# A change to a kernel

A Trainium2 kernel in Tile. Each change is traced through the code before it is run; then its result is given, and at the end why.

## The inputs

From the reference program:

~~~python
D_MODEL = 1024
BATCH = 1
SEQ = 2048
DEPTH = 1
DEC_BATCH = 1
DEC_SEQ = 64
PAST_LEN = 4096
CHUNK = 64
Q_BLOCK = 128
H_A = 4
DK_A = 64
DV_A = 2 * DK_A
W_A = H_A * DV_A
H_B = 4
DK_B = 128
DV_B = 128
W_B = H_B * DV_B
QK_A = H_A * 2 * DK_A
QK_B = H_B * DK_B
W_IN = 2 * QK_A + 2 * W_A + 2 * QK_B + 2 * W_B + 2 * D_MODEL
EPS = 1e-6
kernel_name = "hybrid_diffattn_retention_stream_step"
_drawn_inputs = setup_inputs
def setup_inputs(seed: int = 0) -> dict:
    key = jax.random.key(seed)
    ks = jax.random.split(key, 20)
    f32 = jnp.float32
    nrm = lambda k, shape: jax.random.normal(k, shape, f32)
    return {
        "x_prompt": nrm(ks[0], (BATCH, SEQ, D_MODEL)),
        "x_sample": nrm(ks[1], (DEC_BATCH, DEC_SEQ, D_MODEL)),
        "cache_k_diff": nrm(ks[2], (DEPTH, DEC_BATCH, PAST_LEN, H_A, 2, DK_A)),
        "cache_v_diff": nrm(ks[3], (DEPTH, DEC_BATCH, PAST_LEN, H_A, DV_A)),
        "state_ret": nrm(ks[4], (DEPTH, DEC_BATCH, H_B, DK_B, DV_B)),
        "norm_g": 1.0 + 0.02 * nrm(ks[5], (DEPTH, D_MODEL)),
        "w_in": nrm(ks[6], (DEPTH, D_MODEL, W_IN)) * D_MODEL ** -0.5,
        "b_gate": 0.01 * nrm(ks[7], (DEPTH, 2, D_MODEL)),
        "qn_g": 1.0 + 0.02 * nrm(ks[8], (DEPTH, DK_A)),
        "kn_g": 1.0 + 0.02 * nrm(ks[9], (DEPTH, DK_A)),
        "lam_q1": 0.1 * nrm(ks[10], (DEPTH, DK_A)),
        "lam_k1": 0.1 * nrm(ks[11], (DEPTH, DK_A)),
        "lam_q2": 0.1 * nrm(ks[12], (DEPTH, DK_A)),
        "lam_k2": 0.1 * nrm(ks[13], (DEPTH, DK_A)),
        "subln_g": 1.0 + 0.02 * nrm(ks[14], (DEPTH, DV_A)),
        "w_o_diff": nrm(ks[15], (DEPTH, W_A, D_MODEL)) * W_A ** -0.5,
        "w_o_ret": nrm(ks[16], (DEPTH, W_B, D_MODEL)) * W_B ** -0.5,
        "w_out": nrm(ks[17], (DEPTH, D_MODEL, D_MODEL)) * D_MODEL ** -0.5,
    }
def setup_inputs(seed=0):
    import zlib
    import numpy as np
    out = dict(_drawn_inputs(seed))
    spreads = {}
    factors = {'b_gate': 8.0, 'qn_g': 8.0, 'lam_q1': 8.0, 'lam_q2': 3.18, 'subln_g': 8.0}
    for name, (base, spread) in spreads.items():
        noise = np.random.default_rng([zlib.crc32(name.encode()), seed]).standard_normal(out[name].shape)
        drawn = base * np.exp(spread * noise) if base else spread * noise
        out[name] = __import__('jax').numpy.asarray(drawn.astype(out[name].dtype))
    for name, factor in factors.items():
        out[name] = (out[name] * factor).astype(out[name].dtype)
    return out
~~~

## The kernel

This version passes the check below. Parts that the changes do not touch are left out, as marked.

~~~python
from contextlib import ExitStack
import numpy as np
import concourse.bass as bass
import concourse.tile as tile
from concourse import mybir
F32 = mybir.dt.float32
F32R = mybir.dt.float32r
F16 = mybir.dt.float16
AF = mybir.ActivationFunctionType
ALU = mybir.AluOpType
AX = mybir.AxisListType
PSUM = bass.MemoryType.PSUM
T = 2048
NS = 64
TT = T + NS
D = 1024
KC = 8
PAST = 4096
EPS = 1e-6
SLOPES = [2.0 ** -2, 2.0 ** -4, 2.0 ** -6, 2.0 ** -8]
GAMMA = [1.0 - 2.0 ** (-5.0 - h) for h in range(4)]
KB_SCALE = 128.0 ** -0.5
GW = 264
FARW = 1920
NEAR0 = 384
ROWS = 8
BUFS = {"raw": 2, "sq": 1, "thi": 2, "tlo": 2, "ev": 2, "q": 2, "K": 4, "V": 4, "ath": 2, "atl": 2,
        "ws": 4, "w": 12, "r_o": 1, "r_sq": 1, "r_y": 1, "state": 2,
        "mm": 2, "s": 2, "at": 2, "pv": 1, "tp": 1,
        "oz": 9, "og": 17, "gt": 6, "m": 18, "xt": 2, "yt": 2}
LAT = 250.0
DMA_LAT = 2600.0
QUANT = 6
XFLY = 5
class Res:
    def __init__(self, n):
        self.free = [0.0] * n
class Task:
    def __init__(self, gen, prio, seq):
        self.gen, self.prio, self.seq, self.wake = gen, prio, seq, 0.0
class Hybrid:
    def __init__(self, tc, ins, outs):
        self.tc = tc
        self.nc = tc.nc
        self.i = ins
        self.o = outs
        self.pe = self.act = self.dve = self.pool = self.dma = 0.0
        self.tasks = []
        self.seq = 0
        self.res = {k: Res(n) for k, n in BUFS.items()}
        self.res["row"] = Res(ROWS)
        self.live = {"z": 0, "w": 0, "r": 0}
        self.done = set()
    def spawn(self, gen, prio, zone=None):
        if zone:
            gen = self.counted(gen, zone)
            self.live[zone] += 1
        self.seq += 1
        self.tasks.append(Task(gen, prio, self.seq))
    def counted(self, gen, zone):
        yield from gen
        self.live[zone] -= 1
    def loop(self):
        while self.tasks:
            self.tasks.sort(key=lambda t: (t.prio, t.seq))
            best = None
            for t in self.tasks:
                if t.wake() if callable(t.wake) else t.wake <= self.pe:
                    best = t
                    break
            if best is None:
                self.pe = min(t.wake for t in self.tasks if not callable(t.wake))
                continue
# ... lines 74 to 78 left out
    def take(self, tag, k=1):
        r = self.res[tag]
        if len(r.free) < k:
            yield lambda: len(r.free) >= k
        r.free.sort()
        t = r.free[k - 1]
        del r.free[:k]
        if t > self.pe:
            yield t
    def has(self, *tags):
        return all(self.res[t].free for t in tags)
    def give(self, tag, t, k=1):
        self.res[tag].free += [t] * k
    def P(self, cycles):
        self.pe += cycles / 2.4 + 2.5
        return self.pe + LAT
    def A(self, n, ready=0.0, extra=0.0):
        self.act = max(self.act, ready) + 0.9 * n + 60 + extra
        return self.act + LAT
    def V(self, n, ready=0.0, rate=1.05):
        self.dve = max(self.dve, ready) + rate * n + 65
        return self.dve + LAT
    def G(self, n, ready=0.0):
        self.pool = max(self.pool, ready) + 2.4 * n + 100
        return self.pool + LAT
    def ld(self, dst, src, nbytes=0):
        self.nc.sync.dma_start(dst, src)
        self.dma = max(self.dma, self.pe) + nbytes / 300.0
        return self.dma + DMA_LAT
    st = ld
    def psum(self, tag):
        return self.pp.tile([128, 512], F32, tag=tag, name=tag, bufs=BUFS[tag])
    def sb(self, pool, shape, tag, name=None, dt=F32):
        return pool.tile(shape, dt, tag=tag, name=name or tag, bufs=BUFS.get(tag) or ROWS)
    def row(self, name="row"):
        return self.ap.tile([128, 1024], F32, tag="row", name=name, bufs=ROWS)
# ... lines 115 to 129 left out
    def consts(self):
        nc, i = self.nc, self.i
        cp = self.cp
        def c(name, shape, dt=F32):
            return cp.tile(shape, dt, tag=name, name=name)
        yield 2000
        self.ones = c("ones", [128, 128])
        nc.vector.memset(self.ones, 1.0 / 128.0)
        self.epst = c("epst", [128, 1])
        nc.vector.memset(self.epst, EPS)
        self.fold = c("fold", [128, 64])
        self.ld(self.fold, i["c_fold"])
        self.rzeta = c("rzeta", [128, 8])
        self.ld(self.rzeta, i["c_rzeta"])
        self.qscale = c("qscale", [128, 8])
        for h in range(4):
            nc.vector.memset(self.qscale[:, 2 * h:2 * h + 2], 0.125 / SLOPES[h])
        self.gq = c("gq", [128, 1])
        qn = i["qn_g"].rearrange("o d -> d o")
        self.ld(self.gq[0:64, :], qn)
        self.ld(self.gq[64:128, :], qn)
        self.gk = c("gk", [128, 64])
        self.ld(self.gk, i["kn_g"][0].partition_broadcast(128))
        self.bg = c("bg", [128, 2, 8])
        self.ld(self.bg, i["b_gate"][0].rearrange("a (c p) -> p a c", p=128))
        self.gsub = c("gsub", [128, 1])
        self.ld(self.gsub, i["subln_g"].rearrange("o d -> d o"))
        nc.vector.tensor_scalar_mul(self.gsub, self.gsub, 0.8)
        lam4 = self.row("lam4")[:, :256].rearrange("p (a d) -> p a d", a=4)
        for j, n in enumerate(["lam_q1", "lam_k1", "lam_q2", "lam_k2"]):
            self.ld(lam4[:, j, :], i[n][0].partition_broadcast(128))
        ls = c("ls", [128, 2])
        lj = self.row("lj")[:, :64]
        for j in range(2):
            nc.vector.tensor_tensor_reduce(
                out=lj, in0=lam4[:, 2 * j, :], in1=lam4[:, 2 * j + 1, :], scale=1.0,
                scalar=0.0, op0=ALU.mult, op1=ALU.add, accum_out=ls[:, j:j + 1])
        le = c("le", [128, 2])
        nc.scalar.activation(le, ls, AF.Exp)
        lam = c("lam", [128, 1])
        nc.vector.tensor_sub(lam, le[:, 0:1], le[:, 1:2])
        nc.vector.tensor_scalar_add(lam, lam, 0.2)
        self.nlam = c("nlam", [128, 1])
        nc.vector.tensor_scalar_mul(self.nlam, lam, -1.0)
        self.lsam = c("lsam", [128, 1])
        nc.vector.memset(self.lsam[0:64, :], 1.0)
        nc.vector.tensor_copy(self.lsam[64:128, :], self.nlam[64:128, :])
    def rsqrt_small(self, ms, n, ready, mul=None):
        nc = self.nc
        sp = self.sp
        r = ms.shape[0]
        y = sp.tile([128, 8], F32, tag="sm_y", name="sm_y")[:r, :n]
        t = sp.tile([128, 8], F32, tag="sm_t", name="sm_t")[:r, :n]
        nc.scalar.activation(y, ms, AF.Ln)
        nc.scalar.activation(y, y, AF.Exp, scale=-0.5)
        self.A(n, ready)
        yield self.A(n)
        nc.vector.tensor_mul(t, y, y)
        nc.vector.tensor_mul(t, t, ms)
        nc.vector.tensor_scalar(t, t, -0.5, 1.5, op0=ALU.mult, op1=ALU.add)
        if mul is not None:
            nc.vector.tensor_mul(y, y, mul)
            self.V(n)
        nc.vector.tensor_mul(y, y, t)
        for _ in range(4):
            self.tr = self.V(n, self.act)
        return y
    def xtiles(self, half):
        i = self.i
        t = [(i["x_prompt"][0, 1024 * half + 128 * j:1024 * half + 128 * j + 128, :], 128,
              j // 4, (j % 4) * 128) for j in range(8)]
        if half == 0:
            t.append((i["x_sample"][0], 64, 1, 512))
        return t
    def x_alloc(self, seg):
        xp = self.xp
        n = (512, 576)[seg]
        self.xh[seg] = xp.tile([128, KC, n], F32R, tag=f"xh{seg}", name=f"xh{seg}")
        self.xl[seg] = xp.tile([128, KC, n], F32R, tag=f"xl{seg}", name=f"xl{seg}")
    def x_prep(self, half):
        nc = self.nc
        self.xq = []
        self.xfly = 0
        yield from self.take("row", 2)
        gn = self.row("gn")
        jk = self.row("xjk")
        self.ld(gn, self.i["norm_g"][0].partition_broadcast(128), 1 << 19)
        tiles = self.xtiles(half)
        left = [len(tiles)]
        for j, (src, r, seg, col) in enumerate(tiles):
            yield lambda: self.xfly < XFLY
            self.xfly += 1
            yield from self.take("row")
            xt = self.row("xt")[:r]
            self.xq.append(None)
            self.spawn(self.x_norm(j, xt, jk, gn, self.ld(xt, src, 4096 * r), r, seg, col, left), 1, "w")
        yield lambda: left[0] == 0
        self.give("row", self.pool + LAT, 2)
    def x_norm(self, j, xt, jk, gn, t, r, seg, col, left):
        nc = self.nc
        yield t
        ss = self.sp.tile([128, 1], F32, tag="x_ss", name="x_ss")[:r]
        nc.scalar.activation(jk[:r], xt, AF.Square, accum_out=ss)
        yield self.A(1024, self.pe, 100)
        nc.vector.tensor_scalar(ss, ss, 1.0 / D, EPS, op0=ALU.mult, op1=ALU.add)
        t = self.V(1, self.act)
        yield t
        rs = yield from self.rsqrt_small(ss, 1, t)
        t = self.tr
        yield t
        nc.vector.tensor_scalar_mul(xt, xt, rs)
        t = self.V(512, t)
        yield t
        nc.gpsimd.tensor_mul(xt, xt, gn[:r])
        self.xq[j] = (xt, self.G(1024, t), r, seg, col)
        left[0] -= 1
    def x_tile(self, j):
        nc = self.nc
        yield lambda: len(self.xq) > j and self.xq[j] is not None
        xt, t, r, seg, col = self.xq[j]
        yield t
        for q in range(2):
            tag = "tp" if q == 0 else "pv"
            yield from self.take(tag)
            tp = self.psum(tag)
            for c in range(4):
                nc.tensor.transpose(tp[:, c * r:(c + 1) * r],
                                    xt[:, (4 * q + c) * 128:(4 * q + c + 1) * 128],
                                    self.ident[:r, :r])
                t = self.P(256)
            pv = tp[:, :4 * r].rearrange("p (c t) -> p c t", c=4)
            hi = self.xh[seg][:, 4 * q:4 * q + 4, col:col + r]
            lo = self.xl[seg][:, 4 * q:4 * q + 4, col:col + r]
            nc.scalar.copy(hi, pv)
            nc.vector.tensor_sub(lo, pv, hi.bitcast(F32))
            t2 = self.V(4 * r, self.A(4 * r, t))
            self.give(tag, t2)
        self.give("row", t)
        self.xfly -= 1
        self.xt_ready.append(t2)
    def x_tiles(self, n):
        for j in range(n):
            if j == 0 or j == 4:
                yield lambda: self.seg_free[j // 4] is not None
                yield self.seg_free[j // 4]
                self.seg_free[j // 4] = None
                self.x_alloc(j // 4)
            yield from self.x_tile(j)
    def w_prep(self, c0):
        nc = self.nc
        for q in range(4):
            yield from self.take("ws")
            st = self.sb(self.wp, [128, 2, 256], "ws")
            t = self.ld(st, self.i["w_in"][0, 256 * q:256 * q + 256, c0:c0 + 256]
                        .rearrange("(c p) n -> p c n", p=128), 1 << 18)
            yield from self.take("w", 2)
            if t > self.pe:
                yield t
            h = self.sb(self.wp, [128, 2, 256], "w", "wh", F32R)
            l = self.sb(self.wp, [128, 2, 256], "w", "wl", F32R)
            nc.scalar.copy(h, st)
            t = self.A(512, self.pe)
            if self.wn < 4:
# ... lines 293 to 295 left out
            else:
                nc.gpsimd.tensor_sub(l, st, h.bitcast(F32))
                t = self.G(512, t)
            self.wn += 1
            self.give("ws", t)
            self.wq.append((h, l, t))
    def w_loader(self):
        self.wn = 0
        for half in range(2):
            for c0 in self.order[half]:
                yield from self.w_prep(c0)
    def w_unit(self, us, c):
        if len(us) <= c // 2:
            yield lambda: len(self.wq) > 0
            us.append(self.wq.pop(0))
        u = us[c // 2]
        if u[2] > self.pe:
            yield u[2]
        return u[0][:, c % 2], u[1][:, c % 2]
    def mm_group(self, ps, n, us, wsl, x, wfirst, last):
        nc = self.nc
        seg, xsl = x
        for c in range(KC):
            a, b = yield from self.w_unit(us, c)
            a, b = a[:, wsl], b[:, wsl]
            xh, xl = self.xh[seg][:, c, xsl], self.xl[seg][:, c, xsl]
            ops = ((a, xh), (a, xl), (b, xh)) if wfirst else ((xh, a), (xh, b), (xl, a))
            for i, (p, q) in enumerate(ops):
                nc.tensor.matmul(ps, p, q, start=c == 0 and i == 0, stop=c == KC - 1 and i == 2)
                self.P(n)
            if c % 2:
                if last:
                    self.give("w", self.pe + LAT, 2)
                if c < KC - 1:
                    yield self.pe
    def natural(self, half, fin, fresh=False):
        us = []
        tiles = self.xtiles(half)
        for j, (src, r, seg, col) in enumerate(tiles):
            if fresh:
                yield lambda: len(self.xt_ready) > j
                yield self.xt_ready[j]
            yield from self.take("mm")
            ps = self.psum("mm")[:r, :256]
            yield from self.mm_group(ps, 256, us, slice(0, 256), (seg, slice(col, col + r)), False,
                                     j == len(tiles) - 1)
            t0 = 1024 * half + 128 * j if j < 8 else T
            self.spawn(fin(ps, r, t0, self.pe + LAT), 0, "w")
            yield self.pe
    def fin_qk(self, which, g):
        nc = self.nc
        ep = self.ep
        def fin(ps, r, t0, t):
            yield from self.take("raw")
            yield from self.take("sq")
            raw = self.sb(ep, [128, 256], "raw")[:r]
            sq = self.sb(ep, [128, 256], "sq")[:r]
            ms = self.sp.tile([128, 8], F32, tag="ms", name="ms")[:r, :4]
            nc.scalar.copy(raw, ps)
            nc.scalar.activation(sq, ps, AF.Square)
            self.A(256, t)
            t = self.A(256, t)
            self.give("mm", t)
            yield t
            nc.vector.tensor_reduce(ms, sq.rearrange("p (g d) -> p g d", d=64),
                                    axis=AX.X, op=ALU.add)
            nc.vector.tensor_scalar(ms, ms, 1.0 / 64, EPS, op0=ALU.mult, op1=ALU.add)
            t = self.V(256, t)
            self.give("sq", t)
            t = self.V(4)
            yield t
            qs = self.qscale[:r, 4 * g:4 * g + 4] if which == "q" else None
            rs = yield from self.rsqrt_small(ms, 4, t, qs)
            raw3 = raw.rearrange("p (g d) -> p g d", d=64)
            nc.vector.tensor_mul(raw3, raw3, rs.unsqueeze(2).to_broadcast([r, 4, 64]))
            t = self.V(256)
            ts = 0
            if which == "k":
                nc.vector.tensor_mul(raw3, raw3,
                                     self.gk[:r].unsqueeze(1).to_broadcast([r, 4, 64]))
                t = self.V(256)
                yield t
# ... lines 378 to 382 left out
            yield t
            yield from self.take("tp")
            tp = self.psum("tp")
            for h in range(2):
                nc.tensor.transpose(tp[:, h * r:(h + 1) * r], raw[:, h * 128:(h + 1) * 128],
                                    self.ident[:r, :r])
                t = self.P(256)
            self.give("raw", max(t, ts))
            yield from self.take("thi")
            yield from self.take("tlo")
            hi = self.sb(ep, [128, 256], "thi", dt=F32R)[:, :2 * r]
            lo = self.sb(ep, [128, 256], "tlo", dt=F32R)[:, :2 * r]
            pt = tp[:, :2 * r]
            if which == "q":
                nc.scalar.activation(hi, pt, AF.Identity, scale=self.gq)
                nc.vector.scalar_tensor_tensor(out=lo, in0=pt, scalar=self.gq, in1=hi.bitcast(F32),
                                               op0=ALU.mult, op1=ALU.subtract)
                dst = self.qT
            else:
                nc.scalar.copy(hi, pt)
                nc.vector.tensor_sub(lo, pt, hi.bitcast(F32))
                dst = self.kT
            t1 = self.A(256, t, 90)
            t2 = self.V(256, t1)
            self.give("tp", t2)
            for d, s, tag, w in zip(dst, (hi, lo), ("thi", "tlo"), (t1, t2)):
                if w > self.pe:
                    yield w
# ... lines 411 to 413 left out
    def fin_va(self, g):
        nc = self.nc
        ep = self.ep
        def fin(ps, r, t0, t):
# ... lines 418 to 420 left out
            raw = self.sb(ep, [128, 256], "raw")[:r]
            hi = self.sb(ep, [128, 256], "thi", dt=F32R)[:r]
            lo = self.sb(ep, [128, 256], "tlo", dt=F32R)[:r]
            nc.scalar.copy(hi, ps)
            t1 = self.A(256, t)
            nc.scalar.copy(raw, ps)
            t2 = self.A(256, t)
            nc.vector.tensor_sub(lo, ps, hi.bitcast(F32))
            t3 = self.V(256, t1)
            self.give("mm", max(t2, t3))
            if t0 < T:
                dst = self.o["v_prompt"][0, 0, t0:t0 + r, 2 * g:2 * g + 2]
# ... lines 433 to 435 left out
            gsl = slice(256 * g, 256 * g + 256)
            self.give("thi", self.st(self.vN[0][t0:t0 + r, gsl], hi.bitcast(F32), 1 << 17))
            yield t2
            td = self.st(dst.rearrange("t h e -> t (h e)"), raw, 1 << 17)
            if t0 == T:
                td = self.st(self.vsN[:, gsl], raw, 1 << 16)
            self.give("raw", td)
            yield t3
            self.give("tlo", self.st(self.vN[1][t0:t0 + r, gsl], lo.bitcast(F32), 1 << 17))
        return fin
    def fin_vb(self, g):
        nc = self.nc
        ep = self.ep
        def fin(ps, r, t0, t):
            yield from self.take("raw")
            raw = self.sb(ep, [128, 256], "raw")[:r]
            nc.scalar.copy(raw, ps)
            t = self.A(256, t)
            self.give("mm", t)
            yield t
            self.give("raw", self.st(self.vbN[t0:t0 + r, 256 * g:256 * g + 256], raw, 1 << 17))
        return fin
    def transposed(self, half, dst, d0, scale=None, grouped=True, final=False):
        us = []
        groups = [(0, 0, 512), (1, 0, 256), (1, 256, 320)] if half == 0 else [(0, 0, 512), (1, 0, 512)]
        for ct in range(2):
            for k, (seg, col, n) in enumerate(groups):
                yield from self.take("mm")
                ps = self.psum("mm")[:, :n]
                last = ct == 1 and k == len(groups) - 1
                yield from self.mm_group(ps, n, us, slice(128 * ct, 128 * ct + 128),
                                         (seg, slice(col, col + n)), True, last)
                t0 = 1024 * half + 512 * seg + col
                self.spawn(self.fin_t(ps, n, dst[d0 + ct], t0, scale, grouped, self.pe + LAT), 0, "w")
                if final and ct == 1 and (k == 0 or last):
                    self.seg_free[seg] = self.pe + LAT
                yield self.pe
    def fin_t(self, ps, n, dst, t0, scale, grouped, t):
        nc = self.nc
        yield from self.take("ev")
        ev = self.sb(self.ep, [128, 512], "ev")[:, :n]
        if scale is None:
            nc.scalar.copy(ev, ps)
        else:
            nc.scalar.mul(ev, ps, scale)
        t = self.A(n, t)
        self.give("mm", t)
        yield t
        self.give("ev", self.put(dst, ev, t0, n, grouped))
# ... lines 485 to 499 left out
    def rms_t(self, ps, n, gain, t, tag, tmp=None):
        nc = self.nc
        if tmp is None:
            for k in ("r_o", "r_sq", "r_y"):
                yield from self.take(k)
            tmp = [self.sb(self.tp_, [128, 256], k)[:, :n] for k in ("r_o", "r_sq", "r_y")]
            own = True
        else:
            own = False
        o, sq, y = tmp
        nc.scalar.activation(sq, ps, AF.Square)
        t1 = self.A(n, t)
        nc.scalar.copy(o, ps)
        t2 = self.A(n, t)
        self.give(tag, t2)
        yield t1
        yield from self.take("tp")
        mb = self.psum("tp")[:, :n]
        nc.tensor.matmul(mb, self.ones, sq, start=True, stop=True)
        t = self.P(4 * n)
        yield t
# ... lines 521 to 547 left out
    def attn_tables(self):
        ap = self.ap
        self.dfar = ap.tile([128, FARW], F16, tag="dfar", name="dfar", bufs=1)
        self.ld(self.dfar, self.i["c_dfar"], 1 << 19)
        self.dnear = ap.tile([128, 512], F32, tag="dnear", name="dnear", bufs=1)
        self.ld(self.dnear, self.i["c_dnear"], 1 << 18)
# ... lines 554 to 563 left out
                k = self.sb(ap, [128, 1024], "K", dt=F32R)
# ... lines 565 to 572 left out
                v = self.sb(ap, [128, 8, 128], "V", dt=F32R)
# ... lines 574 to 577 left out
    def load_q(self, h, p):
        t0 = 256 * p
        yield from self.take("q")
        q = self.sb(self.ap, [128, 3, 256], "q", dt=F32R)
        qh = self.qT[0][h, :, t0:t0 + 256].rearrange("(c d) t -> d c t", c=2)
        self.ld(q[0:64, 0:2].bitcast(F32), qh, 1 << 17)
        self.ld(q[64:128, 0:2].bitcast(F32), qh, 1 << 17)
        t = self.ld(q[:, 2].bitcast(F32), self.qT[1][h, :, t0:t0 + 256], 1 << 17)
        self.qs.append((q, t))
    def q_loader(self, half):
        for h in range(4):
            yield from self.head_in(half, h)
            for p in range(4 * half, 4 * half + 4):
                yield from self.load_q(h, p)
    def head_in(self, half, h):
        k = f"kqv{h // 2}{half}"
        yield lambda: k in self.done
        yield self.marks[k] + 9000
    def h_loader(self, half):
        for h in range(4):
            yield from self.head_in(half, h)
            yield from self.load_head(half, h)
    def chunks(self, nk):
        n = nk // 128
        if n <= 4:
            return [(0, nk)]
        if n > 8:
            m = [(0, 512), (512, 512)]
            return m + [(1024 + a, b) for a, b in self.chunks(nk - 1024)]
        last = 4 if n != 5 else 3
        return [(0, nk - 128 * last), (nk - 128 * last, 128 * last)]
# ... lines 609 to 622 left out
    def qk_block(self, h, p, b, ks, q, pair):
        nc = self.nc
        sp = self.sp
# ... lines 626 to 630 left out
        for c in range(2):
            yield from self.take("row", nu)
            units = [self.row() for _ in range(nu)]
            accs = sp.tile([128, 8], F32, tag="a_acc", name="a_acc")
# ... lines 635 to 657 left out
            if len(ch) > 1:
                mx = sp.tile([128, 1], F32, tag="a_mx", name="a_mx")
# ... lines 660 to 666 left out
    def softmax(self, st, nk, b, pair):
        nc = self.nc
        sp = self.sp
        ls = []
        rows = []
        for units, mx, t in st:
            us = [u[:, :min(1024, nk - 1024 * k)] for k, u in enumerate(units)]
            rows.append(us)
            lp = sp.tile([128, 2], F32, tag="a_lp", name="a_lp")
# ... lines 676 to 682 left out
        w = sp.tile([128, 2], F32, tag="a_w", name="a_w")
        for c in range(2):
            lsum = ls[c][:, 0:1]
            if len(rows[0]) > 1:
                lsum = sp.tile([128, 1], F32, tag="a_ls", name="a_ls")
# ... lines 688 to 706 left out
    def at_pv(self, h, p, vs, tv, pair, last_pair):
# ... lines 708 to 713 left out
        pv = self.psum("pv")[:, :256]
        nkt = 2 * p + 2
        done = [0.0]
        def mms(segs, ah, al, t2):
            if t2 > self.pe:
                yield t2
# ... lines 720 to 771 left out
    def sample_attn(self):
        nc = self.nc
        ap, sp = self.ap, self.sp
# ... lines 775 to 781 left out
        for h in range(4):
# ... lines 783 to 795 left out
            tail = sp.tile([128, 64], F32, tag="s_tail", name="s_tail", bufs=2)
            accs = sp.tile([128, 16], F32, tag="s_acc", name="s_acc")
# ... lines 798 to 855 left out
            mx = sp.tile([128, 9], F32, tag="s_mx", name="s_mx")
# ... lines 857 to 862 left out
            lp = sp.tile([128, 16], F32, tag="s_lp", name="s_lp")
# ... lines 864 to 888 left out
                kn = self.sb(self.ap, [128, 4, 128], "K", "kn")
# ... lines 890 to 895 left out
                vc = self.sb(self.ap, [128, 4, 128], "V", "vc")
# ... lines 897 to 903 left out
    def sample_pv(self, h, units, tail, te, lp, oall):
        nc = self.nc
        ap, sp = self.ap, self.sp
        yield te[-1]
        w = sp.tile([128, 1], F32, tag="s_w", name="s_w")
# ... lines 909 to 911 left out
        for _ in range(3):
            tw = self.V(9)
        yield from self.take("pv")
        pv = self.psum("pv")[:, :128]
        done = [0.0]
        def mms(m, nt, r, a, tag, t):
            yield lambda: len(self.vcs) > 0
            vc, t2 = self.vcs.pop(0)
            yield max(t, t2)
            for k in range(nt):
                nc.tensor.matmul(pv, a[:r, 128 * k:128 * k + 128], vc[:r, k, :],
                                 start=m == 0 and k == 0, stop=m == 8)
                done[0] = self.P(512)
            self.give(tag, done[0])
            self.give("V", done[0])
            yield self.pe
# ... lines 928 to 962 left out
    def ret_tables(self):
        u = self.row("rtab")
        self.rmask = u[:, 0:512].rearrange("p (h t) -> p h t", h=4)
        self.rxi = u[:, 512:1024].rearrange("p (h t) -> p h t", h=4)
        self.ld(self.rmask, self.i["c_rmask"], 1 << 18)
        self.t_rt = self.ld(self.rxi, self.i["c_rxi"], 1 << 18)
# ... lines 969 to 974 left out
        def v3(u, k):
            return u[:, 512 * k:512 * k + 4 * r].rearrange("p (h t) -> p h t", h=4)
# ... lines 977 to 1057 left out
    def ret_some(self, b0, n):
        yield from self.take("row")
        self.ret_tables()
        self.ret_at = 0
        for k in range(n):
            yield lambda: self.live["r"] < 2
            self.spawn(self.ret_block(k, 128 * (b0 + k), 128, b0 + k == 0), 3, "r")
        yield lambda: self.live["r"] == 0
        self.give("row", self.dve + LAT)
    def ret_sample(self):
# ... lines 1068 to 1079 left out
        self.state, self.t_state = None, 0.0
    def split_load(self, stp, tag, h, l, src, n, slot):
        for q in range(4):
            sl = slice(256 * q, 256 * q + 256)
            yield from self.take(tag)
            s = self.sb(stp, [128, GW], tag, "wst")[:, :256]
            t = self.ld(s, src[:, sl], 1 << 17)
            self.spawn(self.split_fin(tag, h[:, sl], l[:, sl], s, t, (n + q) % 3 == 0, slot), 2)
            yield self.pe
# ... lines 1089 to 1102 left out
    def load_wo(self):
        pool = self.z3
        self.wo = [[], []]
        for br, name in enumerate(("w_o_diff", "w_o_ret")):
            for kt in range(4):
                h = pool.tile([128, 1024], F32R, tag=f"{name}h{kt}", name=f"{name}h{kt}")
                l = pool.tile([128, 1024], F32R, tag=f"{name}l{kt}", name=f"{name}l{kt}")
                slot = []
                self.wo[br].append((h, l, slot))
                yield from self.split_load(pool, "oz", h, l, self.i[name][0, 128 * kt:128 * kt + 128, :], kt, slot)
    def load_wout(self):
        pool = self.z4
        for ct in range(8):
            h = pool.tile([128, 1024], F32R, tag=f"woh{ct}", name=f"woh{ct}")
            l = pool.tile([128, 1024], F32R, tag=f"wol{ct}", name=f"wol{ct}")
            slot = []
            self.wout.append((h, l, slot))
            yield from self.split_load(pool, "gt", h, l, self.i["w_out"][0, 128 * ct:128 * ct + 128, :], ct, slot)
# ... lines 1121 to 1203 left out
    def m_fin(self, g, ct, pss):
# ... lines 1205 to 1207 left out
        gs, tg = self.gts.pop(0)
        yield max(tg, pss[0][2])
        for br in range(2):
            ps, tag, t = pss[br]
# ... lines 1212 to 1215 left out
        yield t
        nc.gpsimd.tensor_add(gs[0], gs[0], gs[1])
        t = self.G(GW, t)
        yield from self.take("m", 2)
        h = self.sb(pb, [128, 256], "m", "mh", F32R)
        l = self.sb(pb, [128, 256], "m", "ml", F32R)
        yield t
        nc.scalar.copy(h, gs[0][:, :256])
        t1 = self.A(256, t)
        sh, sl = self.ms[0][:, ct, 8 * g:8 * g + 8], self.ms[1][:, ct, 8 * g:8 * g + 8]
        nc.vector.tensor_copy(sh, gs[0][:, 256:GW])
        nc.vector.tensor_sub(sl, gs[0][:, 256:GW], sh.bitcast(F32))
# ... lines 1228 to 1230 left out
        nc.vector.tensor_sub(l, gs[0][:, :256], h.bitcast(F32))
        t2 = self.V(256, t1)
        self.give("gt", t2, 2)
        self.mq[g].append((h, l, t2))
    def y_tile(self, g, sel, r, x, y):
        nc = self.nc
        pb = self.z4
        run = []
        for nh in range(2):
            nsl = slice(512 * nh, 512 * nh + 512)
            yield from self.take("xt")
            xt = self.sb(pb, [128, 512], "xt", "oxt")[:r]
            tx = self.ld(xt, x[:, nsl], 2048 * r)
            yield from self.take("at")
            run.append((nsl, xt, tx, self.psum("at")[:r]))
        for ct, nh in [(c, k) for k in range(2) for c in range(7)] + [(7, 0), (7, 1)]:
            nsl, xt, tx, ps = run[nh]
            yield lambda: len(self.wout) > ct and len(self.wout[ct][2]) == 4 and len(self.mq[g]) > ct
            h, l, t = self.mq[g][ct]
            if sel is None:
                h, l = self.ms[0][:, ct, :], self.ms[1][:, ct, :]
            else:
                h, l = sel(h), sel(l)
            wh, wl, tw = self.wout[ct]
            if max(t, *tw) > self.pe:
                yield max(t, *tw)
            nc.tensor.matmul(ps, h, wh[:, nsl], start=ct == 0, stop=False)
            nc.tensor.matmul(ps, h, wl[:, nsl], start=False, stop=False)
            nc.tensor.matmul(ps, l, wh[:, nsl], start=False, stop=ct == 7)
            for _ in range(3):
                t = self.P(512)
            yield self.pe
            if ct == 7:
                self.spawn(self.y_fin(ps, xt, y[:, nsl], r, max(t, tx)), 0)
    def y_fin(self, ps, xt, y, r, t):
        nc = self.nc
        yield from self.take("yt")
        yt = self.sb(self.z4, [128, 512], "yt", "oyt")[:r]
        yield t
        nc.vector.tensor_add(yt, ps, xt)
        t = self.V(512, t)
        self.give("at", t)
        self.give("xt", t)
        yield t
        self.give("yt", self.st(y, yt, 2048 * r))
    def out_stream(self):
        self.wout, self.gts = [], []
        self.mq = [[] for _ in range(8)]
        self.spawn(self.gate_prep(), 0)
        self.spawn(self.load_wout(), 2)
        for g in range(8):
            og = []
            for ct in range(8):
                yield from self.m_tile(g, ct, og)
            for tt in range(2):
                t0 = 256 * g + 128 * tt
                yield from self.y_tile(g, lambda h, tt=tt: h[:, 128 * tt:128 * tt + 128], 128,
                                       self.i["x_prompt"][0, t0:t0 + 128, :],
                                       self.o["y_prompt"][0, t0:t0 + 128, :])
            self.give("m", self.pe + LAT, 16)
        yield from self.y_tile(7, None, 64, self.i["x_sample"][0], self.o["y_sample"][0])
    def w_stream(self):
        self.wq = []
        qa, ka, va, za, qb, kb, vb, zb, ga, gb = range(0, 5120, 512)
        gb = 5120
        fva = [(va + 256 * g, lambda half, g=g, f=f: self.natural(half, self.fin_va(g), f))
               for g in range(2) for f in (True, False)]
        fva, fva0 = fva[1::2], fva[0]
        fk = [(ka + 256 * g, lambda half, g=g: self.natural(half, self.fin_qk("k", g))) for g in range(2)]
        fq = [(qa + 256 * g, lambda half, g=g: self.natural(half, self.fin_qk("q", g))) for g in range(2)]
        m0, m1 = (None, "kqv0"), (None, "kqv1")
        first = ORD(fva0, fva, fk, fq, m0, m1)
        seq = []
        for g in range(2):
            seq.append((vb + 256 * g, lambda half, g=g: self.natural(half, self.fin_vb(g))))
        for base, dst, n, sc in ((qb, self.qbT, 2, None), (kb, self.kbT, 2, KB_SCALE)):
            for g in range(n):
                seq.append((base + 256 * g, lambda half, dst=dst, g=g, sc=sc:
                            self.transposed(half, dst, 2 * g, sc, False)))
        seq.append((None, "ret"))
        for base, dst, n in ((za, self.zaT, 2), (zb, self.zbT, 2), (ga, self.gaT, 4), (gb, self.gbT, 4)):
            for g in range(n):
                fin = base == gb and g == n - 1
                seq.append((base + 256 * g, lambda half, dst=dst, g=g, fin=fin:
                            self.transposed(half, dst, 2 * g, final=fin)))
        seqs = [f + seq for f in first]
        self.order = [[c for c, _ in q if c is not None] for q in seqs]
        self.spawn(self.w_loader(), 0, "w")
        self.seg_free = [0.0, 0.0]
        self.xh, self.xl = [None, None], [None, None]
        self.xt_ready = []
        self.spawn(self.x_prep(0), 0, "w")
        self.spawn(self.x_tiles(9), 2, "w")
        for half in range(2):
            for k, (c0, f) in enumerate(seqs[half]):
                if c0 is None:
                    self.spawn(self.mark(f"{f}{half}"), 0)
                else:
                    yield from f(half)
                if half == 0 and k == len(seqs[0]) - 2:
                    self.spawn(self.x_prep(1), 1, "w")
                    self.xt_ready = []
                    self.spawn(self.x_tiles(8), 2, "w")
        yield lambda: self.live["w"] == 0
        self.z2.close()
        self.z4 = self.es.enter_context(self.tc.tile_pool(name="p3b", bufs=1))
        self.ms = [self.z4.tile([128, 8, 64], F32R, tag=f"ms{j}", name=f"ms{j}") for j in range(2)]
        self.spawn(self.out_stream(), 8)
    def mark(self, name):
        yield lambda: True
        self.done.add(name)
        self.marks[name] = self.pe
    def z_stream(self):
        for half in range(2):
            yield lambda: f"kqv0{half}" in self.done
            if half == 0:
                self.attn_tables()
            self.heads, self.qs = [], []
            self.spawn(self.h_loader(half), 0, "z")
            self.spawn(self.q_loader(half), 0, "z")
            for h in range(4):
                yield from self.attn_head(half, h)
                if half == 1 and h in RETB:
                    yield lambda: "ret1" in self.done
                    yield self.marks["ret1"] + 6000
                    yield from self.ret_some(*RETB[h])
            if half == 0:
                self.n_spv = 0
                yield from self.sample_attn()
                yield lambda: "ret0" in self.done
                yield self.marks["ret0"] + 6000
                yield from self.ret_sample()
                yield from self.ret_some(0, 8)
        yield self.t_state
        self.st(self.o["ret_prompt"][0, 0].rearrange("h d e -> d h e"),
                self.state.rearrange("p (h e) -> p h e", h=4), 1 << 18)
        yield lambda: self.live["z"] == 0
        self.z1.close()
        self.z3 = self.es.enter_context(self.tc.tile_pool(name="p3a", bufs=1, side="right"))
        self.ogs = []
        self.spawn(self.load_wo(), 3)
        yield lambda: self.live["w"] == 0 and hasattr(self, "z4")
        self.spawn(self.out_prep(), 1)
    def run(self):
        tc, nc = self.tc, self.nc
        es = self.es = ExitStack()
        self.scratch()
        self.cp = es.enter_context(tc.tile_pool(name="cp", bufs=1))
        self.pp = es.enter_context(tc.tile_pool(name="pp", bufs=2, space=PSUM))
        self.sp = es.enter_context(tc.tile_pool(name="small", bufs=6))
        z1 = self.z1 = ExitStack()
        z2 = self.z2 = ExitStack()
        self.ap = z1.enter_context(tc.tile_pool(name="att", bufs=ROWS, side="right"))
        self.tp_ = z1.enter_context(tc.tile_pool(name="tmp", bufs=1, side="right"))
        self.ep = z2.enter_context(tc.tile_pool(name="evac", bufs=2))
        self.wp = z2.enter_context(tc.tile_pool(name="wts", bufs=2))
        self.xp = z2.enter_context(tc.tile_pool(name="xT", bufs=1))
        nc.scalar.preload_act_table_set("natural_log_exp_and_others")
        self.marks = {}
        ET = mybir.EngineType
        with tc.manual_schedule(engines=MANUAL(ET)):
            self.ident = self.cp.tile([128, 128], F32, tag="ident", name="ident")
            self.ld(self.ident, self.i["c_ident"])
            self.spawn(self.consts(), 0)
            self.spawn(self.w_stream(), 9)
            self.spawn(self.z_stream(), 4)
            self.loop()
        es.close()
def MANUAL(ET):
    return {ET.PE, ET.Activation, ET.DVE}
TLS = False
RETB = {2: (8, 4), 3: (12, 4)}
def ORD(va0, va, k, q, m0, m1):
    return ([va0, va[1], k[0], k[1], q[0], m0, q[1], m1],
            [va0, k[0], q[0], m0, va[1], k[1], q[1], m1])
def const_arrays():
    c = {}
    c["c_ident"] = np.eye(128, dtype=np.float32)
    c["c_fold"] = np.concatenate([np.eye(64), np.eye(64)]).astype(np.float32)
    q = np.arange(128)[:, None]
    jf = np.arange(FARW)[None, :] - FARW
    c["c_dfar"] = (-(q - jf)).astype(np.float16)
    jn = np.arange(512)[None, :] - NEAR0
    c["c_dnear"] = np.where(jn // 64 > q // 64, -1.0e30, -np.abs(q - jn)).astype(np.float32)
    qs = (np.arange(128) % 64)[:, None]
    c["c_sbase"] = (-(512 + qs - np.arange(512)[None, :])).astype(np.float32)
    c["c_sself"] = (-np.abs(qs - np.arange(64)[None, :])).astype(np.float32)
    lg = np.log(np.array(GAMMA))
    s = np.arange(128)[:, None, None]
    t = np.arange(128)[None, None, :]
    m = np.exp(np.abs(s - t) * lg[None, :, None]) * (s // 64 <= t // 64)
    c["c_rmask"] = m.astype(np.float32)
    c["c_rxi"] = np.broadcast_to(np.exp((t + 1.0) * lg[None, :, None]), (128, 4, 128)).astype(np.float32)
    p = np.arange(128)[:, None]
    z = np.zeros((128, 8))
    z[:, :4] = np.exp((127.0 - p) * lg[None, :])
    z[:64, 4:] = np.exp((63.0 - p[:64]) * lg[None, :])
    c["c_rzeta"] = z.astype(np.float32)
    return c
_INS = ["x_prompt", "x_sample", "cache_k_diff", "cache_v_diff", "state_ret", "norm_g", "w_in", "b_gate",
        "qn_g", "kn_g", "lam_q1", "lam_k1", "lam_q2", "lam_k2", "subln_g", "w_o_diff", "w_o_ret", "w_out"]
_OUTS = [("y_prompt", (1, T, D)), ("y_sample", (1, NS, D)), ("k_prompt", (1, 1, T, 4, 2, 64)),
         ("v_prompt", (1, 1, T, 4, 128)), ("ret_prompt", (1, 1, 4, 128, 128)),
         ("k_sample", (1, 1, NS, 4, 2, 64)), ("v_sample", (1, 1, NS, 4, 128)),
         ("ret_sample", (1, 1, 4, 128, 128))]
def kernel(**inputs):
    import concourse.bacc as _bacc
    from concourse.bass_utils import run_bass_kernel_spmd as _run
    nc = _bacc.Bacc("TRN2", target_bir_lowering=False, num_devices=1)
    arrays, ins, outs = {}, {}, {}
    given = {n: np.ascontiguousarray(inputs[n]) for n in _INS}
    given.update(const_arrays())
    for n, a in given.items():
        arrays[f"in_{n}_dram"] = a
        ins[n] = nc.dram_tensor(f"in_{n}_dram", a.shape, mybir.dt.from_np(a.dtype), kind="ExternalInput").ap()
    for n, shape in _OUTS:
        outs[n] = nc.dram_tensor(f"out_{n}_dram", shape, F32, kind="ExternalOutput").ap()
    with tile.TileContext(nc, schedule_with_timeline_sim=TLS) as tc:
        Hybrid(tc, ins, outs).run()
    r = _run(nc, [arrays], core_ids=[0])
    return tuple(r.results[0][f"out_{n}_dram"] for n, _ in _OUTS)
~~~

## The check

Each version is built for the chip and then run in the instruction-level simulator with its race detector on. The run must end, and the outputs must be finite and agree with the reference within bounds. A version can fail by a data race, a semaphore race, a deadlock, NaN or inf, wrong values, a read of memory that it has not written, or a refusal by the build. The simulator fills memory that was never written with NaN and refuses most reads of bytes that still belong to an earlier tile. Tile gives a tile its slot at its first write; tiles of one tag take their slots in the order in which the code first writes them, while other ready work may be reordered; a deadlock over slots is found when the kernel is built. The race detector takes semaphore waits and drains, with what follows from them, as order. Queue order serves between TensorE's matmuls and transposes, except in the row-tile case below; on another engine it does not order a compute instruction's write after an earlier compute instruction's read, whatever the distance. It also counts as data races, when nothing orders them, two engines on one PSUM bank and 32-partition quadrant, reads included; two matmuls from different row tiles of one tiling mode into one bank and quadrant; and two Pool instructions in which different Q7 cores both read or both write the same 16 partitions, the cores being counted from each operand's start partition. A wait on an engine's compute instruction covers its earlier compute instructions. Most reads of SBUF or PSUM bytes last written under another tensor's name are refused, padding included.

## Change 1, to the kernel above

~~~diff
--- before.py
+++ after.py
@@ -31,7 +31,7 @@
 LAT = 250.0
 DMA_LAT = 2600.0
 QUANT = 6
-XFLY = 5
+XFLY = 4
 class Res:
     def __init__(self, n):
         self.free = [0.0] * n
@@ -174,7 +174,7 @@
         self.lsam = c("lsam", [128, 1])
         nc.vector.memset(self.lsam[0:64, :], 1.0)
         nc.vector.tensor_copy(self.lsam[64:128, :], self.nlam[64:128, :])
-    def rsqrt_small(self, ms, n, ready, mul=None):
+    def rsqrt_small(self, ms, n, ready, mul=None, out=None):
         nc = self.nc
         sp = self.sp
         r = ms.shape[0]
@@ -190,16 +190,19 @@
         if mul is not None:
             nc.vector.tensor_mul(y, y, mul)
             self.V(n)
-        nc.vector.tensor_mul(y, y, t)
+        nc.vector.tensor_mul(y if out is None else out, y, t)
         for _ in range(4):
             self.tr = self.V(n, self.act)
         return y
     def xtiles(self, half):
         i = self.i
-        t = [(i["x_prompt"][0, 1024 * half + 128 * j:1024 * half + 128 * j + 128, :], 128,
-              j // 4, (j % 4) * 128) for j in range(8)]
+        xT = i["x_prompt_T"].rearrange("(c p) t -> p c t", p=128)
+        t = []
+        for j in range(8):
+            t0 = 1024 * half + 128 * j
+            t.append((i["x_prompt"][0, t0:t0 + 128, :], xT[:, :, t0:t0 + 128], 128, j // 4, (j % 4) * 128))
         if half == 0:
-            t.append((i["x_sample"][0], 64, 1, 512))
+            t.append((i["x_sample"][0], i["x_sample_T"].rearrange("(c p) t -> p c t", p=128), 64, 1, 512))
         return t
     def x_alloc(self, seg):
         xp = self.xp
@@ -207,64 +210,53 @@
         self.xh[seg] = xp.tile([128, KC, n], F32R, tag=f"xh{seg}", name=f"xh{seg}")
         self.xl[seg] = xp.tile([128, KC, n], F32R, tag=f"xl{seg}", name=f"xl{seg}")
     def x_prep(self, half):
-        nc = self.nc
         self.xq = []
         self.xfly = 0
-        yield from self.take("row", 2)
-        gn = self.row("gn")
-        jk = self.row("xjk")
-        self.ld(gn, self.i["norm_g"][0].partition_broadcast(128), 1 << 19)
-        tiles = self.xtiles(half)
-        left = [len(tiles)]
-        for j, (src, r, seg, col) in enumerate(tiles):
+        for j, (src, srcT, r, seg, col) in enumerate(self.xtiles(half)):
             yield lambda: self.xfly < XFLY
             self.xfly += 1
-            yield from self.take("row")
+            yield from self.take("row", 2)
             xt = self.row("xt")[:r]
+            xT = self.row("xT")[:, :8 * r].rearrange("p (c t) -> p c t", c=8)
             self.xq.append(None)
-            self.spawn(self.x_norm(j, xt, jk, gn, self.ld(xt, src, 4096 * r), r, seg, col, left), 1, "w")
-        yield lambda: left[0] == 0
-        self.give("row", self.pool + LAT, 2)
-    def x_norm(self, j, xt, jk, gn, t, r, seg, col, left):
+            t = self.ld(xt, src, 4096 * r)
+            self.spawn(self.x_norm(j, xt, xT, t, self.ld(xT, srcT, 4096 * r), r, seg, col), 1, "w")
+    def x_norm(self, j, xt, xT, t, tT, r, seg, col):
         nc = self.nc
         yield t
         ss = self.sp.tile([128, 1], F32, tag="x_ss", name="x_ss")[:r]
-        nc.scalar.activation(jk[:r], xt, AF.Square, accum_out=ss)
-        yield self.A(1024, self.pe, 100)
+        nc.scalar.activation(xt, xt, AF.Square, accum_out=ss)
+        t = self.A(1024, self.pe, 100)
+        self.give("row", t)
+        yield t
         nc.vector.tensor_scalar(ss, ss, 1.0 / D, EPS, op0=ALU.mult, op1=ALU.add)
         t = self.V(1, self.act)
         yield t
-        rs = yield from self.rsqrt_small(ss, 1, t)
+        rs = self.sp.tile([128, 1], F32, tag="x_rs", name="x_rs")[:r]
+        yield from self.rsqrt_small(ss, 1, t, out=rs)
         t = self.tr
-        yield t
-        nc.vector.tensor_scalar_mul(xt, xt, rs)
-        t = self.V(512, t)
-        yield t
-        nc.gpsimd.tensor_mul(xt, xt, gn[:r])
-        self.xq[j] = (xt, self.G(1024, t), r, seg, col)
-        left[0] -= 1
+        yield tT
+        nc.gpsimd.tensor_mul(xT, xT, self.gT.unsqueeze(2).to_broadcast([128, 8, r]))
+        self.xq[j] = (xT, rs, t, self.G(8 * r, tT), r, seg, col)
     def x_tile(self, j):
         nc = self.nc
         yield lambda: len(self.xq) > j and self.xq[j] is not None
-        xt, t, r, seg, col = self.xq[j]
-        yield t
-        for q in range(2):
-            tag = "tp" if q == 0 else "pv"
-            yield from self.take(tag)
-            tp = self.psum(tag)
-            for c in range(4):
-                nc.tensor.transpose(tp[:, c * r:(c + 1) * r],
-                                    xt[:, (4 * q + c) * 128:(4 * q + c + 1) * 128],
-                                    self.ident[:r, :r])
-                t = self.P(256)
-            pv = tp[:, :4 * r].rearrange("p (c t) -> p c t", c=4)
-            hi = self.xh[seg][:, 4 * q:4 * q + 4, col:col + r]
-            lo = self.xl[seg][:, 4 * q:4 * q + 4, col:col + r]
-            nc.scalar.copy(hi, pv)
-            nc.vector.tensor_sub(lo, pv, hi.bitcast(F32))
-            t2 = self.V(4 * r, self.A(4 * r, t))
-            self.give(tag, t2)
-        self.give("row", t)
+        xT, rs, t, tg, r, seg, col = self.xq[j]
+        yield t
+        yield from self.take("tp")
+        rb = self.psum("tp")[:, :r]
+        nc.tensor.matmul(rb, rs.to_broadcast([r, 128]), self.ident[:r, :r], start=True, stop=True)
+        t = self.P(4 * r)
+        yield max(t, tg)
+        hi = self.xh[seg][:, :, col:col + r]
+        lo = self.xl[seg][:, :, col:col + r]
+        nc.vector.tensor_mul(xT, rb.unsqueeze(1).to_broadcast([128, 8, r]), xT)
+        t = self.V(8 * r, max(t, tg))
+        self.give("tp", t)
+        nc.scalar.copy(hi, xT)
+        nc.vector.tensor_sub(lo, xT, hi.bitcast(F32))
+        t2 = self.V(8 * r, self.A(8 * r, t))
+        self.give("row", t2)
         self.xfly -= 1
         self.xt_ready.append(t2)
     def x_tiles(self, n):
@@ -331,7 +323,7 @@
     def natural(self, half, fin, fresh=False):
         us = []
         tiles = self.xtiles(half)
-        for j, (src, r, seg, col) in enumerate(tiles):
+        for j, (_, _, r, seg, col) in enumerate(tiles):
             if fresh:
                 yield lambda: len(self.xt_ready) > j
                 yield self.xt_ready[j]
@@ -1391,6 +1383,8 @@
         with tc.manual_schedule(engines=MANUAL(ET)):
             self.ident = self.cp.tile([128, 128], F32, tag="ident", name="ident")
             self.ld(self.ident, self.i["c_ident"])
+            self.gT = self.cp.tile([128, 8], F32, tag="gT", name="gT")
+            self.ld(self.gT, self.i["norm_g"][0].rearrange("(c p) -> p c", p=128))
             self.spawn(self.consts(), 0)
             self.spawn(self.w_stream(), 9)
             self.spawn(self.z_stream(), 4)
@@ -1439,6 +1433,8 @@
     nc = _bacc.Bacc("TRN2", target_bir_lowering=False, num_devices=1)
     arrays, ins, outs = {}, {}, {}
     given = {n: np.ascontiguousarray(inputs[n]) for n in _INS}
+    given["x_prompt_T"] = np.ascontiguousarray(given["x_prompt"][0].T)
+    given["x_sample_T"] = np.ascontiguousarray(given["x_sample"][0].T)
     given.update(const_arrays())
     for n, a in given.items():
         arrays[f"in_{n}_dram"] = a
~~~

### Trace

1. The diff, hunk by hunk.
- `XFLY` goes from 5 to 4.
- `rsqrt_small` gets `out=None`, which redirects its last DVE multiply.
- `xtiles` returns 5-tuples with a transposed DRAM view `[128, 8, r]`.
- `x_prep` drops the rows `gn` and `jk`, and takes two slots of tag `row` per tile (`xt`, `xT`), with two DMAs.
- `x_norm` squares `xt` in place, writes a new small tile `x_rs` and multiplies `xT` by `self.gT` on Pool.
- `x_tile` replaces eight transposes over `tp` and `pv` with one matmul into `tp`, a DVE multiply, an ACT copy and a DVE subtract.
- `natural` unpacks the 5-tuple.
- `run` adds `gT` `[128, 8]` in `cp`, loaded by DMA.
- `kernel` adds the DRAM inputs `x_prompt_T` and `x_sample_T`.

2. `rsqrt_small`. The new line is `nc.vector.tensor_mul(y if out is None else out, y, t)`. `fin_qk` passes no `out` and still receives `y`. `x_norm` passes `rs`, whose only write is this one, at width n=1. The returned `y` is ignored there. `self.tr` is set as before. This closes.

3. DRAM views. `given["x_prompt"][0].T` is (1024, 2048), and the rearrangement gives `[128, 8, 2048]`. For j=0, half 0, the slice is columns 0:128; for j=4 it is 512:640; for j=7, half 1, it is 1920:2048. The sample view is `[128, 8, 64]`, against `row[:, :512]` split as 8 by 64. `ins[n]` is filled from `given` after both entries are added. Partition p, chunk c holds feature 128c+p, as the old transposes laid it out. `gT` from `"(c p) -> p c"` holds the same feature. Shapes and indices agree.

4. Arithmetic and operands in `x_tile`. The stationary `rs.to_broadcast([r, 128])` has K=r and M=128; the moving operand is `ident[:r, :r]`. The result is rb[m, t] = rs[t] on all 128 partitions, one start/stop group of at most 512 bytes in one bank. Then `tensor_mul(xT, rb..., xT)` has one PSUM and one SBUF input, within the limit of one PSUM tensor input that the Trainium skill gives in "PSUM — Partial Sum Buffer". The Pool multiply touches SBUF only. x times gain times rs is the same value as before, up to rounding. `hi` and `lo` split from `xT` as they did from `pv`. Nothing wrong in the values.

5. Can `x_rs` be overwritten early? Pool `small` has 6 buffers; `xfly` falls only after the matmul that reads `rs` has been emitted, so at most 4 are alive. Six suffice.

6. Row accounting in the emitter. `take("row", 2)` per tile, `give("row", t)` after the Square and `give("row", t2)` after the subtract: two taken, two given. With `XFLY = 4` that is 8 of `ROWS = 8`. The emitter's own book balances. Does every user of the tag go through that book? `consts` does not: `lam4 = self.row("lam4")` and `lj = self.row("lj")` have no `take`. These need two real slots.

7. When are those rows emitted in relation to the x rows? `run` spawns `consts` (prio 0), `w_stream` (9), `z_stream` (4). `consts` first does `yield 2000`. `z_stream` blocks on `kqv00`. `w_stream` spawns `w_loader`, `x_prep(0)` and `x_tiles(9)`, then stops in `natural` for `xt_ready`. All of that is at `self.pe` = 0, as no PE instruction has been emitted and the printed part of `loop` advances `pe` only when nothing is ready.
- `w_loader` loads one `ws` tile: dma = 2^18/300 = 874, t = 3474, and it yields that time.
- `x_prep(0)`: j=0 takes 2 rows, then xt0 and xT0 DMAs; j=1, 2, 3 likewise. The free list has 8 entries at 0.0, so no `take` yields. After j=3 `xfly` is 4 and it waits.
- The time for xt0 is 874 + 524288/300 + 2600 = 5221; `x_norm(0)` yields it before emitting anything.
The pending wakes are 2000, 3474, 5221 and above, so `pe` becomes 2000 and `consts` runs. The handling of a yielded value lies in lines 74 to 78, left out; `t.wake <= self.pe` and `min(t.wake ...)` show it is an absolute time.

8. Real slots at that point. First writes of tag `row` in code order are xt0, xT0, xt1, xT1, xt2, xT2, xt3, xT3, eight DMA writes filling all eight slots. The ninth is `lam4`, written by `self.ld(lam4[:, j, :], ...)`; the tenth is `lj`, written by DVE. In the old version the order was `gn` and xt0 to xt4, six slots, with `jk` not yet written because its first write is the Square in `x_norm`. Then `lam4` was the seventh and `lj` the eighth, which fits exactly. The new code has two too many.

9. Can one of the eight be released so that `lam4` gets a slot? An `xt` row is finished after `nc.scalar.activation(xt, xt, AF.Square, accum_out=ss)` on ACT. An `xT` row ends still later, after the DVE subtract in `x_tile`, which needs `rs`, which needs that Square. So the first possible release needs a Square on ACT.

10. What stands ahead of the Square on ACT? `consts` has no further yield after 2000, so it emits `nc.scalar.activation(le, ls, AF.Exp)` at 2000, while the earliest `x_norm` emits at 5221. `tc.manual_schedule(engines=MANUAL(ET))` names PE, Activation and DVE, so these keep the emitted order. The Exp reads `ls`, written by `tensor_tensor_reduce(out=lj, in0=lam4[...], ... accum_out=ls[...])`. That reads `lam4`, which has no slot.

11. The ring is: DMA into `lam4` waits for a row; the row waits for Square of some xt; Square stands behind Exp(le) on ACT; Exp waits for `ls`; `ls` waits for `lam4`. DVE repeats it: the x work of `x_norm` stands behind the `lj` reduction. Freedom of the DMA and Pool queues does not help, since the two needed engines are in manual order, and `lam4` cannot go ahead of the x tiles, whose first writes come earlier in the code. The ring does not depend on timing within the simulator.

12. Remaining places. Freed `pv` only loses a user. The in-place Square reads and writes the same elements in one instruction. `gT` is loaded before any Pool read of it and Tile orders the two. Later rounds of `take("row", 2)` compete with attention rows in the book, but are not reached.

13. Weighing. Values, shapes and operand rules hold. The fault found is the slot cycle: eight x rows fill the tag before the two uncounted rows of `consts`, whose results gate ACT and DVE ahead of every release. It is met when the kernel is built, before any simulated run. The forecast is a deadlock over slots of tag `row`; what remains uncertain is only the unseen lines of `loop`.

Verdict before the run: it deadlocks (chance of passing: 5 in 100).

### Result

The version deadlocked.

~~~text
DeadlockException: Deadlock detected!
Tile lam4_147 (needed by I-148, InstDMACopy from kernel.py::105) is waiting for a slot of tag 'row' of pool 'att' (bufs=8); all of that tag's slots are held by xT_107, xT_111, xT_115, xT_119, xt_106, xt_110, xt_114, xt_118.
Tile ws_371 (needed by I-372, InstDMACopy from kernel.py::105) is waiting for a slot of tag 'ws' (without tag= or offset=, a tile's tag is its name) of pool 'wts' (bufs=4); all of that tag's slots are held by ws_104, ws_170, ws_254, ws_325.
If the tiles on a line above must be live at the same time, raise bufs= for their tag or give some of them another tag.
  line 1444, in kernel: with tile.TileContext(nc, schedule_with_timeline_sim=TLS) as tc:
~~~

## Trying a fix

Steps 8 to 11 found it: `lam4_147` is the uncounted ninth first write of `row` behind the eight holders `xt_106` to `xT_119`. `ws_371` is likely a consequence. Emitting `consts` before the x rows removes the ring and keeps `XFLY = 4`; the other printed `row` users take slots first.

~~~diff
--- before.py
+++ after.py
@@ -133,5 +133,5 @@
         def c(name, shape, dt=F32):
             return cp.tile(shape, dt, tag=name, name=name)
-        yield 2000
+        yield 0
         self.ones = c("ones", [128, 128])
         nc.vector.memset(self.ones, 1.0 / 128.0)
~~~

`consts` has priority 0 and wakes at 0, so `lam4` and `lj` get the first two slots. Six x rows fill the rest; the last two wait for releases that need no x work. Nothing was emitted on ACT, DVE or PE before 2000, so their order should stay, as should the emitter's book. A wake of zero already occurs in `seg_free`. A numerical fault or race hidden behind the deadlock remains the main risk. Chance of passing: 88 in 100.

The patched version passed the check.

The pass confirms that emitting `consts` first removes the slot cycle, and it showed no second fault; the patched version was not run on a chip. The patch cures the fault and keeps `XFLY = 4`. It gives up a place in line: xt3 and xT3 now wait for slots that `lam4` and `lj` release, and `lam4` and `lj` still bypass the book. That `consts` runs to its end before the x rows rests on how `loop` treats a yielded 0, in lines left out; the pass agrees with that reading. "Nothing was emitted on ACT": `nc.scalar.preload_act_table_set(...)` was, ahead of `consts` in both versions.

## Why change 1 failed

The deciding rule, from the statement of Tile in the check, is that tiles of one tag are first written in code order and take slots at that first write, so a later tile cannot pass earlier ones that hold every slot. Before the change, six x-side rows stood ahead of `lam4` and `lj`, and `jk` came only with a later Square. That left exactly two slots, though no booking reserved them.

On a chip. The build stops while the instructions are being ordered, so no program exists and nothing reaches a chip.

The trace in hindsight. The trace's forecast of a deadlock was right, and steps 8 to 11 decided it. Step 7 relied on reading how `loop` treats a yielded value, whose lines are left out; the message, with `lam4_147` after all eight x tiles, settles that doubt. Step 10 placed the ACT order correctly, but did not mention that the `w_prep` copies queue behind the same Exp, which likely explains the `ws` line. The patched version keeps the changed x path as it was, so its pass agrees with steps 3 to 5 in the simulator.

To carry over. When a change alters how many tiles of a tag are taken up front, count every first write of that tag in code order, including setup tiles that bypass the kernel's own slot bookkeeping. Where they outnumber the slots, check whether every release that a waiting tile could use depends on that tile, through data or through the order of an engine kept in manual order.
